# A change to a kernel

A Trainium2 kernel in raw Bass. Each change is traced through the code before it is run; then its result is given, and at the end why.

## The inputs

From the reference program:

~~~python
D_MODEL = 1024
BATCH = 1
SEQ = 1024
DEPTH = 2
GRID_W = 64
CTX_LEN = 256
EPS = 1e-6
NEG_INF = -1e30
HEAD_DIM = 64
N_Q_HEADS = (D_MODEL // 2) // HEAD_DIM
N_KV_HEADS = N_Q_HEADS // 4
Q_GROUP = N_Q_HEADS // N_KV_HEADS
WINDOW = 128
BLOCK = 128
ROPE_BASE = 10000.0
ATT_WIDTH = N_Q_HEADS * HEAD_DIM
KV_WIDTH = N_KV_HEADS * HEAD_DIM
GM_WIDTH = D_MODEL // 2
GM_GROUPS = 8
GM_GROUP_DIM = GM_WIDTH // GM_GROUPS
CHUNK = 128
Q_END = ATT_WIDTH
KV_END = Q_END + 2 * KV_WIDTH
IN_WIDTH = KV_END + 2 * GM_WIDTH
MIX_WIDTH = ATT_WIDTH + GM_WIDTH
POOL_SIZES = (2, 4, 8, 16)
POOL_GROUPS = len(POOL_SIZES)
POOL_GROUP_DIM = D_MODEL // POOL_GROUPS
D_FF_DENSE = 256 * ((8 * D_MODEL // 3 + 255) // 256)
N_EXPERTS = 8
TOP_K = 2
D_FF_EXPERT = 7 * D_MODEL // 2
N_EVEN = (DEPTH + 1) // 2
N_ODD = DEPTH // 2
kernel_name = "hybrid_window_gmlp_pool_moe_dit"
_drawn_inputs = setup_inputs
def setup_inputs(seed: int = 0) -> dict:
    key = jax.random.key(seed)
    ks = jax.random.split(key, 24)
    D = D_MODEL
    f32 = jnp.float32
    nrm = lambda k, shp, s: jax.random.normal(k, shp, f32) * s
    return {
        "x": nrm(ks[0], (BATCH, SEQ, D), 1.0),
        "c": nrm(ks[1], (BATCH, D), 1.0),
        "ctx": nrm(ks[2], (BATCH, CTX_LEN, D), 1.0),
        "c_ctx": nrm(ks[3], (D,), 1.0),
        "w_ada": nrm(ks[4], (DEPTH, D, 6 * D), D ** -0.5),
        "b_ada": nrm(ks[5], (DEPTH, 6 * D), 0.02),
        "w_in": nrm(ks[6], (N_EVEN, D, IN_WIDTH), D ** -0.5),
        "attn_sink": nrm(ks[7], (N_EVEN, N_Q_HEADS), 1.0),
        "gm_gain": 1.0 + nrm(ks[8], (N_EVEN, GM_WIDTH), 0.1),
        "gm_w_s": nrm(ks[9], (N_EVEN, GM_GROUPS, CHUNK, CHUNK), CHUNK ** -0.5),
        "gm_b_s": 1.0 + nrm(ks[10], (N_EVEN, GM_GROUPS, CHUNK), 0.1),
        "w_out": nrm(ks[11], (N_EVEN, MIX_WIDTH, D), MIX_WIDTH ** -0.5),
        "ffn_w_gate": nrm(ks[12], (N_EVEN, D, D_FF_DENSE), D ** -0.5),
        "ffn_w_up": nrm(ks[13], (N_EVEN, D, D_FF_DENSE), D ** -0.5),
        "ffn_w_down": nrm(ks[14], (N_EVEN, D_FF_DENSE, D), D_FF_DENSE ** -0.5),
        "pool_w": nrm(ks[15], (N_ODD, POOL_GROUPS, POOL_GROUP_DIM, POOL_GROUP_DIM), POOL_GROUP_DIM ** -0.5),
        "pool_scale": 1.0 + nrm(ks[16], (N_ODD, D), 0.1),
        "router_w": nrm(ks[17], (N_ODD, D, N_EXPERTS), D ** -0.5),
        "moe_w_gate": nrm(ks[18], (N_ODD, N_EXPERTS, D, D_FF_EXPERT), D ** -0.5),
        "moe_w_up": nrm(ks[19], (N_ODD, N_EXPERTS, D, D_FF_EXPERT), D ** -0.5),
        "moe_w_down": nrm(ks[20], (N_ODD, N_EXPERTS, D_FF_EXPERT, D), D_FF_EXPERT ** -0.5),
        "final_gain": 1.0 + nrm(ks[21], (D,), 0.1),
    }
def setup_inputs(seed=0):
    import zlib
    import numpy as np
    out = dict(_drawn_inputs(seed))
    spreads = {}
    factors = {'attn_sink': 31.127}
    for name, (base, spread) in spreads.items():
        noise = np.random.default_rng([zlib.crc32(name.encode()), seed]).standard_normal(out[name].shape)
        drawn = base * np.exp(spread * noise) if base else spread * noise
        out[name] = __import__('jax').numpy.asarray(drawn.astype(out[name].dtype))
    for name, factor in factors.items():
        out[name] = (out[name] * factor).astype(out[name].dtype)
    return out
~~~

## The kernel

This version passes the check below. Parts that the changes do not touch are left out, as marked.

~~~python
from contextlib import ExitStack
import numpy as np
import concourse.bass as bass
from concourse import mybir
P = 128
D = 1024
SEQ = 1024
CTX_LEN = 256
DEPTH = 2
GRID_W = 64
EPS = 1e-6
NEG_INF = -1e30
HEAD = 64
# ... lines 14 to 30 left out
TX = SEQ // P
TC = CTX_LEN // P
# ... lines 33 to 35 left out
TILES_PASS = TOKENS // P
EARLY_TILES = 3
# ... lines 38 to 43 left out
def constants():
    f = np.float32
    out = {"ident": np.eye(P, dtype=f), "ones": np.ones((P, P), f)}
    axis = HEAD // 2
# ... lines 48 to 78 left out
    def sem(name):
        used.append(nc.alloc_semaphore(f"{phase}_{name}"))
        return used[-1]
    ctx.callback(clear)
    return sem
def modulation_phase(nc, mod, dram, keep, first_load):
# ... lines 85 to 87 left out
    with ctx:
        def sb(n, s, d=F):
            return ctx.enter_context(nc.sbuf_tensor(f"mod_{n}", s, d))
# ... lines 91 to 95 left out
        sem = phase_semaphores(nc, ctx, "mod")
# ... lines 97 to 104 left out
        square = sb("square", [P, D])
# ... lines 106 to 113 left out
        small_ld, x_ld = sem("small_ld"), [sem(f"x_ld{i}") for i in range(3)]
# ... lines 115 to 117 left out
        squared, rooted, inverted, normed, eps_ok = (sem(n) for n in ("squared", "rooted", "inverted", "normed", "eps_ok"))
        turned, whole, rounded, split = sem("turned"), sem("whole"), sem("rounded"), sem("split")
        CHUNKS = 2 * D // 512
        GROUPS = [(0, 4, 0), (4, 4, 0), (TX, TC, 2)]
        block = ctx.enter_context(nc.Block())
        @block.sync
        def _(sp):
            sp.dma_start(c_col[:, 0, :], mod["c"].rearrange("a (k p) -> p (a k)", p=P)).then_inc(small_ld, 16)
            sp.dma_start(c_col[:, 1, :], mod["c_ctx"].rearrange("(k p) -> p k", p=P)).then_inc(small_ld, 16)
            sp.dma_start(keep["ident"][:, :], dram["ident"]).then_inc(small_ld, 16)
            x_tiles = mod["x"].rearrange("a (t p) d -> p (a t) d", p=P)
            def load_w(n):
                s = slice(n * 512, (n + 1) * 512)
                sp.dma_start(w_sb[n % WBUF][:, :, :], mod["w_ada"][0, :, s].rearrange("(k p) f -> p k f", p=P))\
                  .then_inc(w_ld[n % WBUF], 16)
                sp.dma_start(b_sb[n % WBUF][:, :], mod["b_ada"][0, s].partition_broadcast(P)).then_inc(w_ld[n % WBUF], 16)
            for n in range(WBUF):
                load_w(n)
            sp.dma_start(x_sb[:, 0:4, :], x_tiles[:, 0:4, :]).then_inc(x_ld[0], 16)
            sp.wait_ge(wide_out, 1)
            load_w(WBUF)
            sp.dma_start(x_sb[:, 4:TX, :], x_tiles[:, 4:TX, :]).then_inc(x_ld[1], 16)
            sp.dma_start(x_sb[:, TX:TX + TC, :], mod["ctx"].rearrange("a (t p) d -> p (a t) d", p=P)).then_inc(x_ld[2], 16)
            first_load(sp)
# ... lines 142 to 181 left out
        def _(act):
            act.wait_ge(small_ld, 48)
            act.activation(c_silu[:, :, :], c_col[:, :, :], ACT.Silu).then_inc(silu, 1)
            act.wait_ge(eps_ok, 1)
            for g, (first, tiles, _) in enumerate(GROUPS):
                act.wait_ge(x_ld[g], 16)
                for t in range(first, first + tiles):
                    if t:
                        act.wait_ge(squared, t)
                    act.activation(square[:, :], x_sb[:, t, :], ACT.Square, accum_out=sums[:, t:t + 1]).then_inc(squared, 1)
                act.wait_ge(squared, first + tiles)
                act.activation(root[:, first:first + tiles], sums[:, first:first + tiles], ACT.Sqrt, scale=1.0 / D,
                               bias=eps[:, 0:1]).then_inc(rooted, 1)
            act.wait_ge(col_out, CHUNKS)
            i = 0
            for first, tiles, col in GROUPS:
                w = tiles * P
                for k in range(KD):
                    act.wait_ge(turned, i + 1)
                    if i >= 2:
                        act.wait_ge(split, i - 1)
                    act.activation(x_full[:, i % 2, 0:w], turn_ps[i % 3][:, 0:w], ACT.Identity,
                                   scale=keep["attn_cols"][:, col, k:k + 1], bias=keep["attn_cols"][:, col + 1, k:k + 1])\
                       .then_inc(whole, 1)
                    act.wait_ge(whole, i + 1)
                    act.activation(keep["x_hi"][:, k, first * P:first * P + w], x_full[:, i % 2, 0:w], ACT.Copy)\
                       .then_inc(rounded, 1)
                    i += 1
        @block.vector
        def _(dve):
# ... lines 212 to 231 left out
            def normalize(g):
                first, tiles, _ = GROUPS[g]
# ... lines 234 to 254 left out
def projection_phase(nc, w_in, w_ada, dram, keep):
# ... lines 256 to 258 left out
    with ctx:
        def sb(n, s, d=F):
            return ctx.enter_context(nc.sbuf_tensor(f"proj_{n}", s, d))
# ... lines 262 to 266 left out
        sem = phase_semaphores(nc, ctx, "proj")
        W = 256
# ... lines 269 to 278 left out
        square = sb("square", [P, W])
# ... lines 280 to 286 left out
        summed, pick_ok, vec_mm, vec_out = (sem(n) for n in ("summed", "pick_ok", "vec_mm", "vec_out"))
        tab_ld, raw_ld = sem("tab_ld"), [sem(f"raw_ld{i}") for i in range(2)]
        rounded, split, mm, turned, turned_out, ready, chain, squared = (
# ... lines 290 to 302 left out
        block = ctx.enter_context(nc.Block())
        @block.sync
        def _(sp):
            rows = w_in.rearrange("a (k p) f -> p (a k) f", p=P)
            for i, piece in enumerate(PIECES):
                if i >= 2:
                    sp.wait_ge(mm, last_unit[i - 2] + 1)
                to, done = raw[i % 2], raw_ld[i % 2]
                at = {"q0": 0, "q1": W, "kv": Q_END, "u0": KV_END, "u1": KV_END + W, "v0": KV_END + 2 * W,
                      "v1": KV_END + 3 * W}[piece]
                if i > 0:
                    sp.dma_start(to[:, :, :], rows[:, :, at:at + W]).then_inc(done, 16)
                if i == 0:
                    sp.dma_start(cos[:, :, :], dram["cos"].rearrange("(t p) f -> p t f", p=P)).then_inc(tab_ld, 16)
                    sp.dma_start(sin[:, :, :], dram["sin"].rearrange("(t p) f -> p t f", p=P)).then_inc(tab_ld, 16)
# ... lines 318 to 406 left out
        def _(dve):
            chain_n = [0]
            def link(ins):
                chain_n[0] += 1
                ins.then_inc(chain, 1)
                dve.wait_ge(chain, chain_n[0])
# ... lines 413 to 447 left out
            for u, (i, t) in enumerate(UNITS):
# ... lines 449 to 463 left out
                if PIECES[i] != "kv":
                    rotate(u, t, 4)
                    whole = with_cos[:, :].rearrange("p (h f) -> p h f", h=4)
# ... lines 467 to 475 left out
                whole = with_cos[:, 0:P].rearrange("p (h f) -> p h f", h=2)
# ... lines 477 to 484 left out
        def _(pool):
            pool.memset(keep["pick"][:, :], 0.0).then_inc(pick_ok, 1)
            pool.wait_ge(pick_ok, 1)
            pool.memset(keep["pick"][:, VEC_ROWS - 1:VEC_ROWS], 1.0).then_inc(pick_ok, 1)
            for j in range(MOD_LOADS):
                layer, vec = REST_VECTORS[j // 2]
                if j >= 2:
                    pool.wait_ge(summed, (j - 1) * KD // 2)
                rows = slice(j % 2 * D // 2, (j % 2 + 1) * D // 2)
                pool.dma_start(w_mod[j % 2][:, :, :], w_ada[layer, rows, vec * D:(vec + 1) * D].rearrange("(k p) f -> p k f", p=P))\
                    .then_inc(w_mod_ld[j % 2], 16)
            pool.wait_ge(vec_out, 1)
            pool.wait_ge(turned_out, len(turns))
def attention_phase(nc, sink, w_ada, dram, keep):
# ... lines 499 to 501 left out
    with ctx:
        def sb(n, s, d=F):
            return ctx.enter_context(nc.sbuf_tensor(f"att_{n}", s, d))
        def ps(n, s):
            return ctx.enter_context(nc.psum_tensor(f"att_{n}_ps", s, F))
        sem = phase_semaphores(nc, ctx, "att")
# ... lines 508 to 513 left out
        w_mod_ld, summed = [sem(f"w_mod_ld{i}") for i in range(2)], sem("summed")
# ... lines 515 to 526 left out
        ld, made, scored, chain, minus_ok, exp_ok = (sem(n) for n in ("ld", "made", "scored", "chain", "minus", "exp"))
        turned, copied, valued, scaled, inverse_ok, written = (
# ... lines 529 to 534 left out
        block = ctx.enter_context(nc.Block())
        @block.sync
        def _(sp):
            sp.dma_start(prob[0][:, 0:3 * P], dram["mask"]).then_inc(ld, 16)
            sp.dma_start(sinks[:, :], sink[0, :].partition_broadcast(P)).then_inc(ld, 16)
            def load_mod(j):
                layer, vec = VECTORS[j // 2]
                if j >= 2:
                    sp.wait_ge(summed, (j - 1) * KD // 2)
                rows = slice(j % 2 * D // 2, (j % 2 + 1) * D // 2)
                sp.dma_start(w_mod[j % 2][:, :, :], w_ada[layer, rows, vec * D:(vec + 1) * D].rearrange("(k p) f -> p k f", p=P))\
                  .then_inc(w_mod_ld[j % 2], 16)
            for j in range(2 * len(VECTORS)):
                load_mod(j)
        @block.tensor
        def _(pe):
# ... lines 551 to 578 left out
            def value(g, quarter):
# ... lines 580 to 587 left out
                tiles = [(j, TX + j) for j in range(TC)] + [(TC + j, first // P + j) for j in range((last - first) // P)]
# ... lines 589 to 605 left out
        def _(dve):
            chain_n = [0]
            def link(ins):
                chain_n[0] += 1
                ins.then_inc(chain, 1)
                dve.wait_ge(chain, chain_n[0])
# ... lines 612 to 656 left out
        def _(act):
            act.wait_ge(ld, 32)
            act.activation(ident_r[:, :], keep["ident"][:, :], ACT.Copy).then_inc(made, 1)
            act.activation(mask_r[:, :], prob[0][:, 0:3 * P], ACT.Copy).then_inc(made, 1)
            def exps(s):
                n, h = STEPS[s]
                first, last, _ = band(n)
                b, less, keys = s % 3, minus[n % 2][:, h:h + 1], last - first + CTX
                act.wait_ge(minus_ok, s + 1)
                if s >= PROBS:
                    act.wait_ge(turned, s - PROBS + 1)
                act.activation(sink_exp[b][:, :], sinks[:, h:h + 1], ACT.Exp, bias=less)
                act.activation(prob[s % PROBS][:, 0:keys], score_ps[s % 2][:, FAR:FAR + keys], ACT.Exp, bias=less,
                               accum_out=sums[b][:, :]).then_inc(exp_ok, 1)
            def copy_turned(s):
                n, h = STEPS[s]
                first, last, _ = band(n)
                g, h, keys = s // GROUP, s % GROUP, last - first + CTX
                act.wait_ge(turned, s + 1)
                if g >= 2:
                    act.wait_ge(valued, g - 1)
                act.activation(prob_t[g % 2][:, 0:keys // P, h, :],
                               turn_ps[:, FAR:FAR + keys].rearrange("p (a q) -> p a q", q=P), ACT.Copy).then_inc(copied, 1)
            S = len(STEPS)
            for s in range(S + 3):
                if s >= 3:
                    copy_turned(s - 3)
                if s < S:
                    exps(s)
        @block.gpsimd
        def _(pool):
            for s, (n, h) in enumerate(STEPS):
                first, last, _ = band(n)
                row = prob[s % PROBS][:, 0:last - first + CTX]
                pool.wait_ge(inverse_ok, s + 1)
                pool.tensor_scalar(row, row, inverse[s % 3][:, 0:1], None, ALU.mult).then_inc(scaled, 1)
def mixer_output_phase(nc, b_ada, gm, ffn_w, dram, keep):
# ... lines 694 to 696 left out
    with ctx:
        def sb(n, s, d=F):
            return ctx.enter_context(nc.sbuf_tensor(f"mix_{n}", s, d))
# ... lines 700 to 704 left out
        sem = phase_semaphores(nc, ctx, "mix")
        GM = D // 2
# ... lines 707 to 717 left out
        gain = sb("gain", [P, GM])
# ... lines 719 to 733 left out
        w_s_ld, gain_ld, vec_ld, bias_ld, x_ld = sem("w_s_ld"), sem("gain_ld"), sem("vec_ld"), sem("bias_ld"), [sem(f"x_ld{i}") for i in range(2)]
# ... lines 735 to 737 left out
        w_turned, w_copied, summed, rooted, rstd_ok, v_ok, mixed, gm_ok = (
            sem(n) for n in ("w_turned", "w_copied", "summed", "rooted", "rstd_ok", "v_ok", "mixed", "gm_ok"))
        turned, cat_rounded, cat_split, y_mm, y_read, x_ok, squared, s_root, s_rstd, x_normed = (
# ... lines 741 to 750 left out
        block = ctx.enter_context(nc.Block())
        x_tiles = gm["x"].rearrange("a (t p) d -> (a t) p d", p=P)
        @block.sync
        def _(sp):
# ... lines 755 to 757 left out
            for b in range(BLOCKS):
                k = slice(b * KB, (b + 1) * KB)
                sp.dma_start(w_raw[:, k, :], blocks[:, k, :]).then_inc(w_ld[b], 16)
                if b == 0:
                    at = 0
                    for layer, vectors in ((0, range(2, 6)), (1, range(6))):
                        rows = b_ada[layer, vectors[0] * D:(vectors[-1] + 1) * D].rearrange("(r d) -> r d", d=512)
# ... lines 765 to 790 left out
        def _(pool):
            pool.memset(first[:, :, :], 0.0).then_inc(made, 1)
            pool.wait_ge(made, 1)
            pool.memset(first[0:1, 0, :], 1.0)
            pool.memset(first[0:2, 1, :], 1.0).then_inc(made, 1)
            pool.wait_ge(made, 2)
            pool.memset(first[0:1, 1, :], 0.0).then_inc(made, 1)
# ... lines 798 to 992 left out
def pool_phase(nc, pool_scale, ident, dram, keep):
# ... lines 994 to 996 left out
    with ctx:
        def sb(n, s, d=F):
            return ctx.enter_context(nc.sbuf_tensor(f"pool_{n}", s, d))
# ... lines 1000 to 1004 left out
        sem = phase_semaphores(nc, ctx, "pool")
# ... lines 1006 to 1017 left out
        square = [sb(f"square{i}", [P, D])[:, :] for i in range(2)]
# ... lines 1019 to 1027 left out
        mod_ld, out_ld, added = (sem(n) for n in ("mod_ld", "out_ld", "added"))
        x_st = keep["pool_stored"]
        x_ld = [sem(f"x_ld{t}") for t in range(TX)]
        squared, rooted, ready = ([sem(f"{n}{i}") for i in range(2)] for n in ("squared", "rooted", "ready"))
        h_rounded, h_split, tables_ok, band_ok = sem("h_rounded"), sem("h_split"), sem("tables_ok"), sem("band_ok")
        chain, eps_ok, scaled_ok, h_ok, diffed, copied, y_mm, y_read, x_ok, normed = (
            sem(n) for n in ("chain", "eps_ok", "scaled_ok", "h_ok", "diffed", "copied", "y_mm", "y_read", "x_ok", "normed"))
        block = ctx.enter_context(nc.Block())
        @block.sync
        def _(sp):
            for t in (*range(READY, TX), *range(READY)):
                sp.dma_start(x[:, t, :], dram["x2"][t * P:(t + 1) * P, :]).then_inc(x_ld[t], 16)
                if t == READY:
                    for i, to in enumerate((shift, scale)):
                        sp.dma_start(to[:, :], dram["pool_mod"][i, :].partition_broadcast(P)).then_inc(mod_ld, 16)
            sp.dma_start(gate[:, :], dram["pool_mod"][2, :].partition_broadcast(P)).then_inc(out_ld, 16)
            sp.dma_start(scales[:, :], pool_scale[0, :].partition_broadcast(P)).then_inc(out_ld, 16)
            for t in range(TX):
                sp.wait_ge(normed, t + 1)
                sp.dma_start(dram["x3"][t * P:(t + 1) * P, :], x[:, t, :]).then_inc(x_st, 16)
                sp.dma_start(dram["xn"][t * P:(t + 1) * P, :], x_norm[:, t, :]).then_inc(x_st, 16)
# ... lines 1049 to 1099 left out
        def _(act):
            def sum_squares(which, t):
                i = which * TX + t
                n = t if which else t - READY
                if n:
                    act.wait_ge(squared[which], n)
                act.activation(square[which], x[:, t, :], ACT.Square, accum_out=sums[:, i:i + 1]).then_inc(squared[which], 1)
                act.wait_ge(squared[which], n + 1)
                act.activation(root[:, i:i + 1], sums[:, i:i + 1], ACT.Sqrt, scale=1.0 / D, bias=eps[:, 0:1]).then_inc(rooted[which], 1)
# ... lines 1109 to 1129 left out
            def norm(t):
                act.wait_ge(x_ok, t + 1)
                sum_squares(1, t)
                act.wait_ge(ready[1], t + 1)
# ... lines 1134 to 1140 left out
            act.wait_ge(eps_ok, 1)
# ... lines 1142 to 1156 left out
        def _(dve):
            chain_n = [0]
            def link(ins):
                chain_n[0] += 1
                ins.then_inc(chain, 1)
                dve.wait_ge(chain, chain_n[0])
            def norm(which, t):
                i = which * TX + t
                n = t if which else t - READY
                dve.wait_ge(rooted[which], n + 1)
                dve.reciprocal(rstd[:, i:i + 1], root[:, i:i + 1]).then_inc(ready[which], 1)
                dve.wait_ge(ready[which], n + 1)
# ... lines 1169 to 1176 left out
            def add_dense(t):
                dve.wait_ge(x_ld[t], 16)
# ... lines 1179 to 1182 left out
            dve.memset(eps[:, :], EPS).then_inc(eps_ok, 1)
# ... lines 1184 to 1195 left out
            for t in range(TX):
# ... lines 1197 to 1202 left out
                if t == 0:
                    dve.wait_ge(out_ld, 32)
                if t < READY:
                    dve.wait_ge(x_ld[t], 16)
# ... lines 1207 to 1219 left out
def routing_phase(nc, router_w, dram, keep):
    F, I = mybir.dt.float32, mybir.dt.int32
    ACT, ALU, AX = mybir.ActivationFunctionType, mybir.AluOpType, mybir.AxisListType
    ctx = ExitStack()
    with ctx:
        def sb(n, s, d=F):
            return ctx.enter_context(nc.sbuf_tensor(f"route_{n}", s, d))
# ... lines 1227 to 1231 left out
        sem = phase_semaphores(nc, ctx, "route")
        E = N_EXPERTS
        router = sb("router", [P, KD, E])
        before = sb("before", [P, P])
# ... lines 1236 to 1246 left out
        either = sb("either", [P, TX, E])
# ... lines 1248 to 1259 left out
        M = MAX_PASSES_PAD
        started, ended, here, part, counts = (sb(n, [P, M, E]) for n in ("started", "ended", "here", "part", "counts"))
# ... lines 1262 to 1279 left out
        ld, turned, h_ok, logit_mm, chain, exp_ok, either_ok, ranked, placed, listed = (
            sem(n) for n in ("ld", "turned", "h_ok", "logit_mm", "chain", "exp_ok", "either_ok", "ranked",
                             "placed", "listed"))
        gap_ok, logit_t_mm, logit_t_out, router_ld = (sem(n) for n in ("gap_ok", "logit_t_mm", "logit_t_out", "router_ld"))
        block = ctx.enter_context(nc.Block())
        @block.sync
        def _(sp):
            sp.dma_start(router[:, :, :], router_w.rearrange("a (k p) e -> p (a k) e", p=P)).then_inc(router_ld, 16)
            for to, name in ((before[:, :], "before"), (ones[:, :], "ones"), (keep["tokens"][:, :], "tokens")):
                sp.dma_start(to, dram[name]).then_inc(ld, 16)
            sp.dma_start(expert_of[:, :], dram["count_up"][0:E].partition_broadcast(P)).then_inc(ld, 16)
            sp.dma_start(pass_of[:, :], dram["count_up"][0:M].partition_broadcast(P)).then_inc(ld, 16)
            sp.dma_start(width_of[:, :], dram["width_starts"].partition_broadcast(P)).then_inc(ld, 16)
            sp.dma_start(half_of[:, :], dram["half_starts"].partition_broadcast(P)).then_inc(ld, 16)
            sp.dma_start(spare_starts[:, :], dram["spare_starts"].partition_broadcast(P)).then_inc(ld, 16)
            sp.dma_start(lanes[:, :], dram["lanes"].partition_broadcast(P)).then_inc(ld, 16)
            sp.dma_start(tile_starts[:, :], dram["tile_starts"].partition_broadcast(P)).then_inc(ld, 16)
            sp.wait_ge(keep["pool_stored"], 32 * TX)
        @block.tensor
        def _(pe):
# ... lines 1300 to 1323 left out
            pe.wait_ge(ld, 16 * 10)
# ... lines 1325 to 1334 left out
        def _(act):
            for i in range(2 * KD):
                k = i % KD
                act.wait_ge(turned, i + 1)
                act.activation(h[i][:, :], turn_ps[i % 3][:, :], ACT.Identity, scale=keep["moe_cols"][:, 0, k:k + 1],
                               bias=keep["moe_cols"][:, 1, k:k + 1]).then_inc(h_ok, 1)
            act.wait_ge(gap_ok, 1)
            act.activation(gap_exp[:, :], gap[:, :], ACT.Exp).then_inc(exp_ok, 1)
        @block.vector
        def _(dve):
            chain_n = [0]
            def link(ins):
                chain_n[0] += 1
                ins.then_inc(chain, 1)
                dve.wait_ge(chain, chain_n[0])
# ... lines 1350 to 1355 left out
            dve.wait_ge(ld, 16 * 10)
# ... lines 1357 to 1389 left out
            link(dve.tensor_scalar(small["gap2"][:, :], small["half"][:, :], float(-ROUND), float(TOKENS), ALU.mult, ALU.add))
            link(dve.tensor_tensor(small["gap2"][:, :], small["gap2"][:, :], small["over"][:, :], ALU.mult))
            link(dve.tensor_scalar(small["room"][:, :], small["gap2"][:, :], -1.0, float(TOKENS), ALU.mult, ALU.add))
# ... lines 1393 to 1397 left out
            link(dve.tensor_tensor(picked[:, :, :], picked[:, :, :], over_tiles(small["gap2"][:, :]), ALU.mult))
            link(dve.tensor_tensor(ranks[:, :, :], ranks[:, :, :], picked[:, :, :], ALU.add))
            link(dve.scalar_tensor_tensor(slots[:, :, :], over_tiles(starts[:, :]), float(TOKENS), ranks[:, :, :],
                                          ALU.mult, ALU.add))
            for i in range(TOP_K):
                link(dve.tensor_tensor(picked[:, :, :], slots[:, :, :], chosen[i][:, :, :], ALU.mult))
# ... lines 1404 to 1410 left out
            link(dve.scalar_tensor_tensor(lane_no[:, :], tile_no[:, :], float(-P), slot_row, ALU.mult, ALU.add))
            dve.tensor_tensor(in_tile[:, :, 1, :], hot[:, :, :],
                              keep["weight"][:, :, :].rearrange("p i t -> p (i t)").unsqueeze(2).to_broadcast([P, M2, L]), ALU.mult)
# ... lines 1414 to 1418 left out
            dve.tensor_tensor(in_tile[:, :, 0, :], in_tile[:, :, 0, :], hot[:, :, :], ALU.mult)
# ... lines 1420 to 1426 left out
            link(dve.tensor_tensor(part[:, :, :], by_expert(starts[:, :]), by_pass, ALU.subtract))
            dve.tensor_tensor(here[:, :, :], started[:, :, :], ended[:, :, :], ALU.mult)
            link(dve.tensor_tensor(counts[:, :, :], part[:, :, :], by_expert(small["room"][:, :]), ALU.mult))
            link(dve.tensor_tensor(counts[:, :, :], counts[:, :, :], by_expert(chose), ALU.add))
            link(dve.tensor_tensor(counts[:, :, :], counts[:, :, :], by_expert(small["room"][:, :]), ALU.min))
            link(dve.tensor_tensor(counts[:, :, :], counts[:, :, :], here[:, :, :], ALU.mult))
            dve.reduce_sum(count[:, :], counts[:, :, :], AX.X)
            link(dve.tensor_tensor(part[:, :, :], here[:, :, :], by_expert(expert_of[:, :]), ALU.mult))
            dve.reduce_sum(table_f[:, 0, :], part[:, :, :], AX.X)
            link(dve.tensor_tensor(above[:, :, :], count[:, :].unsqueeze(2).to_broadcast([P, M, len(WIDTHS)]),
                                   width_of[:, :].unsqueeze(1).to_broadcast([P, M, len(WIDTHS)]), ALU.is_gt))
            link(dve.reduce_sum(table_f[:, 1, :], above[:, :, :], AX.X))
            link(dve.tensor_copy(table_f[:, 0, M - 1:M], ends[:, E - 1:E]))
            dve.tensor_copy(keep["table"][:, :, :], table_f[0:1, :, :])
            dve.wait_ge(listed, 1)
# ... lines 1442 to 1448 stand in the diff
    with ctx:
# ... lines 1450 to 1500 stand in the diff
                act.wait_ge(squared, t + 1)
# ... lines 1502 to 1514 stand in the diff
    passes, C = shape
    gate_w, up_w, down_w = weights
    ctx = ExitStack()
    with ctx:
        def sb(n, s, d=F):
            return ctx.enter_context(nc.sbuf_tensor(f"{name}_{n}", s, d))
        def ps(n):
            return ctx.enter_context(nc.psum_tensor(f"{name}_{n}", [P, TOKENS], F))
        def in_place(n, s):
            raw = nc.alloc_sbuf_tensor_at(f"{name}_raw_{n}", s, F, offset=nc.sbuf_base)
            return sb(n, s, R), raw
        sem = phase_semaphores(nc, ctx, name)
# ... lines 1527 to 1552 left out
        x_loaded, all_stored = (sem(n) for n in ("x_ld", "all_st"))
# ... lines 1554 to 1572 left out
        def wait_stored(eng, p, t):
            if table is not None or p:
                eng.wait_ge(y_stored[t], p * 16 + S0)
# ... lines 1576 to 1580 left out
        block = ctx.enter_context(nc.Block())
# ... lines 1582 to 1651 left out
        def _(sp):
# ... lines 1653 to 1667 left out
            def expert_of(p):
                if table is None:
                    return 0
                return sp.value_load(table[0:1, 0, bass.ds(p, 1)], min_val=0, max_val=gate_w.shape[0] - 1)
# ... lines 1672 to 1688 left out
        def _(pool):
# ... lines 1690 to 1699 left out
            def load_pooled():
                pool.memset(pooled["early_eps"][:, :], EPS).then_inc(pool_ready, 1)
                for t in range(TILES_PASS):
                    pool.wait_ge(y_stored[t], 16)
                    if t >= 2:
                        pool.dma_start(y_out[:, t, :], pool_mod[t - 2, :].partition_broadcast(P)).then_inc(pool_mod_ld, 16)
# ... lines 1706 to 1708 left out
            def scatter_result(p):
                pool.wait_ge(u_done, (p + 1) * C * FB + 1 + U0)
                for t in range(TILES_PASS):
# ... lines 1712 to 1715 left out
                    pool.sem_inc(scattered, 1)
                    results.add(pool, t, y_out[:, t, :]).then_inc(y_stored[t], 16)
            def name_rows(p):
                for t in range(TILES_PASS):
                    pool.wait_ge(y_stored[t], p * 16 + S0)
                results.name_rows(pool, p).then_inc(weighed, 1)
                pool.wait_ge(weighed, p + 1)
            def last_pass(p):
                name_rows(p)
# ... lines 1725 to 1731 stand in the diff
            def one_pass(p):
                if table is not None:
                    name_rows(p)
                if has_next(p):
                    fetch(p + 1)
                if aside and p == 0:
                    for to, rows in aside:
                        pool.dma_start(to, rows).then_inc(aside_ld, 16)
                if table is not None:
                    scatter_result(p)
# ... lines 1742 to 1745 left out
            if table is not None:
# ... lines 1747 to 1749 left out
                for t, rows in enumerate(results.spare_rows):
                    pool.dma_start(rows, y_out[0:1, t, :]).then_inc(y_stored[t], 16)
            if table is None:
                for stored in early["x_st"]:
                    pool.wait_ge(stored, X_STORED)
                each_pass(pool, one_pass)
            else:
                with pool.Fori(0, passes - 1) as p:
                    follows = pool.value_load(table[0:1, 1, bass.ds(p + 1, 1)], min_val=0, max_val=len(WIDTHS))
# ... lines 1759 to 1765 left out
        def _(pe):
# ... lines 1767 to 1788 left out
            def hidden(p, c, par, width, narrow):
# ... lines 1790 to 1792 left out
                for f in range(FB):
                    for bank, w_hi, w_lo, split, freed, done in (
# ... lines 1795 to 1802 left out
                        last.then_inc(done, 1)
# ... lines 1804 to 1820 left out
            def turn_result(p, width, narrow):
                tiles = -(-width // P)
                if narrow:
                    pe.wait_ge(y_whole, p + 1)
                for t in range(tiles):
# ... lines 1826 to 1828 left out
                    for half in range(2):
# ... lines 1830 to 1836 left out
                        last.then_inc(y_turned, KD - (2 * tiles - 1) if final else 1)
# ... lines 1838 to 1916 left out
        def _(act):
            act.sem_inc(silu_done, H0)
            act.sem_inc(y_left, O0)
            def round_up(n, par, raw, hi, loaded, rounded, freed, count):
                act.wait_ge(freed, count)
                act.wait_ge(loaded[par], (n - par) * 8 + 16)
# ... lines 1923 to 1966 left out
            def pass_of_few(p, load_width):
                act.wait_ge(y_turned, p * KD + T0)
                act.dma_start(gate_all, gate_row.partition_broadcast(P)).then_inc(gate_loaded, 16)
# ... lines 1970 to 1984 left out
            def one_pass(p, width, narrow, load_width):
# ... lines 1986 to 2028 left out
                tiles = -(-width // P)
                for t in range(TILES_PASS):
                    if t < tiles:
# ... lines 2032 to 2035 left out
                        act.activation(y_out[:, t, 0:D // 2], y_ps[2 * t % 4][:, :], ACT.Copy, scale=weight_at(t))\
                           .then_inc(y_left, TILES_PASS - tiles + 1 if t == tiles - 1 else 1)
# ... lines 2038 to 2051 left out
        def _(dve):
# ... lines 2053 to 2084 left out
            def whole(p, c, f, width, narrow):
# ... lines 2086 to 2099 left out
            def add(p, c, db, cols, first=False):
# ... lines 2101 to 2106 left out
                else:
                    dve.wait_ge(y_added, (n - 1) * KD + db + 1 + A0)
                    dve.scalar_tensor_tensor(y_t[:, db, 0:cols], y_ps[db % 4][:, 0:cols], gate,
                                             y_t[:, db, 0:cols], ALU.mult, ALU.add).then_inc(y_added, 1)
# ... lines 2111 to 2114 left out
            def whole_few(p, c, par):
# ... lines 2116 to 2118 left out
                dve.tensor_tensor(gated, gated, g_ps[par][:, CHUNK_FF:2 * CHUNK_FF], ALU.mult).then_inc(h_whole, FB)
# ... lines 2120 to 2149 left out
            def one_pass(p, width, narrow, load_width):
# ... lines 2151 to 2155 left out
                def step(c, par, share=2, rest_next=True):
# ... lines 2157 to 2173 left out
                    if share == 1:
                        dve.wait_ge(y_turned, p * KD + T0)
                        if early is not None and p == 0:
                            for stored in early["x_st"]:
                                dve.wait_ge(stored, X_STORED)
# ... lines 2179 to 2225 left out
                tiles = -(-width // P)
                for t in range(tiles):
# ... lines 2228 to 2231 left out
                    dve.tensor_scalar(y_out[:, t, D // 2:D], y_ps[(2 * t + 1) % 4][:, :], weight_at(t), None, ALU.mult)\
                       .then_inc(y_right, TILES_PASS - tiles + 1 if t == tiles - 1 else 1)
# ... lines 2234 to 2245 left out
def backbone(nc, a, tables, out):
    F, R, I = mybir.dt.float32, mybir.dt.float32r, mybir.dt.int32
    dram = dict(tables)
    for name, shape, dtype in (("pool_mod", [4, D], F), ("x2", [SEQ, D], F), ("x3", [SEQ + TOKENS, D], F),
                               ("xn", [SEQ + TOKENS, D], F)):
        dram[name] = nc.dram_tensor(f"scratch_{name}", shape, dtype).ap()
    outer = ExitStack()
    with outer:
        outer.enter_context(nc.allow_non_contiguous_dma(reason="small vectors and tables, one number to a partition"))
        def sb(stack, n, s, d=F):
            return stack.enter_context(nc.sbuf_tensor(n, s, d))
        keep = {
            "ident": sb(outer, "ident", [P, P]),
            "ffn_cols": sb(outer, "ffn_cols", [P, 3, KD]),
            "moe_cols": sb(outer, "moe_cols", [P, 3, KD]),
            "weight": sb(outer, "weight", [P, TOP_K, TX]),
            "token_of": sb(outer, "token_of", [P, LISTED_TILES], I),
            "weight_of": sb(outer, "weight_of", [P, LISTED_TILES]),
            "row_now": sb(outer, "row_now", [P, TILES_PASS], I),
# ... lines 2265 to 2269 left out
        picked = outer.enter_context(nc.semaphore("picked"))
        gathered = outer.enter_context(nc.semaphore("gathered"))
        named = outer.enter_context(nc.semaphore("named"))
        keep["x_st"] = [outer.enter_context(nc.semaphore(f"x_st{i}")) for i in range(2)]
        keep["ffn_first_ld"] = outer.enter_context(nc.semaphore("ffn_first_ld"))
        right, right_short, left, tokens_side = ExitStack(), ExitStack(), ExitStack(), ExitStack()
        with left:
            keep["attn_cols"] = left.enter_context(nc.sbuf_tensor("attn_cols", [P, 4, KD], F))
            keep["c_silu"] = left.enter_context(nc.sbuf_tensor("c_silu", [P, 2, KD], F))
            with right:
                with tokens_side:
# ... lines 2281 to 2284 left out
                    keep["first_ld"] = outer.enter_context(nc.semaphore("first_ld"))
# ... lines 2286 to 2314 left out
        def tile_rows(y):
            return lambda p, t: y[bass.ds((p * TILES_PASS + t) * P, P), :]
# ... lines 2317 to 2320 left out
        with pooling:
            keep["dense_rows"] = sb(pooling, "dense_rows", [P, TILES_PASS, D])
            keep["pool_stored"] = pooling.enter_context(nc.semaphore("pool_stored"))
# ... lines 2324 to 2329 left out
            for name, shape in (("pool_band", [P, groups, 3, P]),
                                ("pool_weights", [P, groups, wide // P, wide])):
                keep[name] = sb(pooling, name, shape)
# ... lines 2333 to 2346 left out
        def slot_tile(pool, p, t, to):
            if t == 0:
                pool.tensor_copy(keep["token_now"][:, :], keep["token_of"][:, bass.ds(p * TILES_PASS, TILES_PASS)]).then_inc(picked, 1)
                pool.wait_ge(picked, p + 1)
            pool.sem_inc(gathered, 1)
            rows = bass.IndirectOffsetOnAxis(ap=keep["token_now"][:, t:t + 1], axis=0)
            if type(p) is int:
                return pool.indirect_dma_start(to, None, dram["xn"], rows)
            return pool.indirect_dma_start(to, None, dram["xn"][0:SEQ, :], rows, bounds_check=SEQ - 1, oob_is_err=False)
        class results:
            weight_now = keep["weight_now"]
            spare_rows = [dram["x3"][SEQ + t:SEQ + t + 1, :] for t in range(TILES_PASS)]
            @staticmethod
            def name_rows(pool, p):
                here = bass.ds(p * TILES_PASS, TILES_PASS)
                pool.tensor_copy(keep["row_now"][:, :], keep["token_of"][:, here]).then_inc(named, 1)
                pool.wait_ge(named, p + 1)
                return pool.tensor_copy(keep["weight_now"][:, :], keep["weight_of"][:, here])
            @staticmethod
            def take(pool, t, to):
                pool.sem_inc(gathered, 1)
# ... lines 2368 to 2376 stand in the diff
                                               rows, None, bounds_check=SEQ - 1, oob_is_err=False, compute_op=mybir.AluOpType.add)
# ... lines 2378 to 2387 stand in the diff
def kernel(**inputs):
    import concourse.bacc as bacc
    from concourse.bass_utils import run_bass_kernel_spmd
    nc = bacc.Bacc("TRN2", target_bir_lowering=False, num_devices=1, dynamic_dma_scratch_size=8192)
    arrays, aps, tables = {}, {}, {}
    def declare(name, a):
        arrays[name] = a
        return nc.dram_tensor(name, a.shape, mybir.dt.from_np(a.dtype), kind="ExternalInput").ap()
    for name in _INS:
        aps[name] = declare(f"in_{name}", np.ascontiguousarray(inputs[name]))
# ... lines 2398 to 2402 left out
    return r.results[0]["out"]
~~~

## The check

Each version is built for the chip and then run in the instruction-level simulator with its race detector on. The run must end, and the outputs must be finite and agree with the reference within bounds. A version can fail by a data race, a semaphore race, a deadlock, NaN or inf, wrong values, a read of memory that it has not written, or a refusal by the build. The simulator fills memory that was never written with NaN and refuses most reads of bytes that still belong to an earlier tile. The race detector takes semaphore waits and drains, with what follows from them, as order. Queue order serves between TensorE's matmuls and transposes, except in the row-tile case below; on another engine it does not order a compute instruction's write after an earlier compute instruction's read, whatever the distance. It also counts as data races, when nothing orders them, two engines on one PSUM bank and 32-partition quadrant, reads included; two matmuls from different row tiles of one tiling mode into one bank and quadrant; and two Pool instructions in which different Q7 cores both read or both write the same 16 partitions, the cores being counted from each operand's start partition. A wait on an engine's compute instruction covers its earlier compute instructions. Most reads of SBUF or PSUM bytes last written under another tensor's name are refused, padding included.

## Change 1, to the kernel above

~~~diff
--- before.py
+++ after.py
@@ -1442,7 +1442,7 @@
             dve.scalar_tensor_tensor(keep["token_of"][:, :], list_ps[:, 0:LISTED_TILES], token_f[:, 0:1], spare_starts[:, :],
                                      ALU.add, ALU.add)
             dve.tensor_copy(keep["weight_of"][:, :], list_ps[:, LISTED_TILES:2 * LISTED_TILES])
-def output_phase(nc, final_gain, dram, keep, out):
+def output_phase(nc, keep, out):
     F, I = mybir.dt.float32, mybir.dt.int32
     ACT, ALU = mybir.ActivationFunctionType, mybir.AluOpType
     ctx = ExitStack()
@@ -1450,51 +1450,31 @@
         def sb(n, s, d=F):
             return ctx.enter_context(nc.sbuf_tensor(f"out_{n}", s, d))
         sem = phase_semaphores(nc, ctx, "out")
-        EARLY = keep["out_early"].shape[1]
-        N = TX + TILES_PASS
-        gain = sb("gain", [P, D])
-        late = sb("late", [P, TX - EARLY, D])
+        N = TILES_PASS
+        gain = keep["out_gain"]
         square = [sb(f"square{i}", [P, D]) for i in range(2)]
         sums, root, rstd = (sb(n, [P, N]) for n in ("sums", "root", "rstd"))
         eps, warm = sb("eps", [P, 1]), sb("warm", [P, 1])
-        ld, eps_ok, squared, rooted, ready, done = (sem(n) for n in ("ld", "eps_ok", "squared", "rooted", "ready", "done"))
-        x_ld = keep["early_ld"] + [sem(f"x_ld{t}") for t in range(EARLY, TX)]
-        stored, summed, written = sem("stored"), sem("summed"), sem("written")
-        x = ([keep["out_early"][:, t, :] for t in range(EARLY)] + [late[:, t, :] for t in range(TX - EARLY)]
-             + [keep["moe_y"][:, t, :] for t in range(TILES_PASS)])
+        eps_ok, squared, rooted, ready, done, summed, written = (
+            sem(n) for n in ("eps_ok", "squared", "rooted", "ready", "done", "summed", "written"))
+        x = [keep["moe_y"][:, t, :] for t in range(N)]
         block = ctx.enter_context(nc.Block())
-        def wait_row(eng, t):
-            if t < TX:
-                eng.wait_ge(x_ld[t], 16)
-            else:
-                eng.wait_ge(summed, t - TX + 1)
-        @block.sync
-        def _(sp):
-            sp.dma_start(gain[:, :], final_gain.partition_broadcast(P)).then_inc(ld, 16)
-            for t in range(EARLY, TX):
-                sp.dma_start(x[t], dram["x3"][t * P:(t + 1) * P, :]).then_inc(x_ld[t], 16)
-            rows = out.rearrange("a (t p) d -> (a t) p d", p=P)
-            for t in range(TX):
-                sp.wait_ge(done, t + 1)
-                sp.dma_start(rows[t], x[t]).then_inc(stored, 16)
-            sp.wait_ge(stored, 16 * TX)
         @block.gpsimd
         def _(pool):
-            for t in range(TILES_PASS):
-                pool.tensor_tensor(x[TX + t], x[TX + t], keep["moe_rows"][:, t, :], ALU.add).then_inc(summed, 1)
-            pool.wait_ge(stored, 16 * TX)
+            for stored in keep["out_st"]:
+                pool.wait_ge(stored, 16 * TX // 2)
             whole = out.rearrange("a s d -> (a s) d")
-            for t in range(TILES_PASS):
-                pool.wait_ge(done, TX + t + 1)
-                pool.indirect_dma_start(whole, bass.IndirectOffsetOnAxis(ap=keep["row_now"][:, t:t + 1], axis=0), x[TX + t], None,
+            for t in range(N):
+                pool.wait_ge(done, t + 1)
+                pool.indirect_dma_start(whole, bass.IndirectOffsetOnAxis(ap=keep["row_now"][:, t:t + 1], axis=0), x[t], None,
                                         bounds_check=SEQ - 1, oob_is_err=False).then_inc(written, 16)
-            pool.wait_ge(written, 16 * TILES_PASS)
+            pool.wait_ge(written, 16 * N)
         @block.scalar
         def _(act):
             act.wait_ge(eps_ok, 1)
             act.activation(warm[:, :], eps[:, :], ACT.Sqrt)
             for t in range(N):
-                wait_row(act, t)
+                act.wait_ge(summed, t + 1)
                 if t >= 2:
                     act.wait_ge(squared, t - 1)
                 act.activation(square[t % 2][:, :], x[t], ACT.Square, accum_out=sums[:, t:t + 1]).then_inc(squared, 1)
@@ -1502,13 +1482,19 @@
                 act.activation(root[:, t:t + 1], sums[:, t:t + 1], ACT.Sqrt, scale=1.0 / D, bias=eps[:, 0:1]).then_inc(rooted, 1)
         @block.vector
         def _(dve):
+            def add_rows(t):
+                dve.tensor_tensor(x[t], x[t], keep["moe_rows"][:, t, :], ALU.add).then_inc(summed, 1)
             dve.memset(eps[:, :], EPS).then_inc(eps_ok, 1)
-            dve.wait_ge(ld, 16)
+            dve.wait_ge(keep["gain_ld"], 16)
+            add_rows(0)
+            add_rows(1)
             for t in range(N):
                 dve.wait_ge(rooted, t + 1)
                 dve.reciprocal(rstd[:, t:t + 1], root[:, t:t + 1]).then_inc(ready, 1)
                 dve.wait_ge(ready, t + 1)
                 dve.scalar_tensor_tensor(x[t], x[t], rstd[:, t:t + 1], gain[:, :], ALU.mult, ALU.mult).then_inc(done, 1)
+                if t + 2 < N:
+                    add_rows(t + 2)
 def expert_mlp_phase(nc, name, shape, weights, columns, ident, rows_of, y_rows, table, aside=None, gate_row=None, results=None, y_out=None, x_rows=None, early=None, pooled=None, x2=None, pool_mod=None):
     F, R = mybir.dt.float32, mybir.dt.float32r
     ACT, ALU, AX = mybir.ActivationFunctionType, mybir.AluOpType, mybir.AxisListType
@@ -1725,7 +1711,7 @@
                 pool.wait_ge(x_turned, p * KD + X0)
                 for t in range(TILES_PASS):
                     results.take(pool, t, x_rows[:, t, :]).then_inc(x_loaded, 16)
-                results.load_early(pool)
+                results.finish_rows(pool)
                 for t in range(TILES_PASS):
                     pool.wait_ge(y_left, p * TILES_PASS + t + 1 + O0)
                     pool.wait_ge(y_right, p * TILES_PASS + t + 1 + O0)
@@ -2368,9 +2354,52 @@
                 return pool.indirect_dma_start(to, None, dram["x3"][0:SEQ, :], bass.IndirectOffsetOnAxis(ap=keep["row_now"][:, t:t + 1], axis=0),
                                                bounds_check=SEQ - 1, oob_is_err=False)
             @staticmethod
-            def load_early(pool):
-                for t, loaded in enumerate(keep["early_ld"]):
-                    pool.dma_start(keep["out_early"][:, t, :], dram["x3"][t * P:(t + 1) * P, :]).then_inc(loaded, 16)
+            def finish_rows(pool):
+                ALU = mybir.AluOpType
+                tiles, square, gain = keep["out_early"][:, 0:2, :], keep["out_early"][:, 2, :], keep["out_gain"]
+                mean, guess, part = (keep["out_norm"][:, i * TX:(i + 1) * TX] for i in range(3))
+                whole = out.rearrange("a (t p) d -> (a t) p d", p=P)
+                chain_n = [0]
+                def link(ins):
+                    chain_n[0] += 1
+                    ins.then_inc(keep["out_chain"], 1)
+                    pool.wait_ge(keep["out_chain"], chain_n[0])
+                def load(n):
+                    if n >= TX + 2:
+                        pool.wait_ge(keep["out_st"][n % 2], 16 * ((n - TX - 2) // 2 + 1))
+                    t = n % TX
+                    pool.dma_start(tiles[:, n % 2, :], dram["x3"][t * P:(t + 1) * P, :]).then_inc(keep["out_ld"][n % 2], 16)
+                pool.dma_start(gain[:, :], a["final_gain"].partition_broadcast(P)).then_inc(keep["gain_ld"], 16)
+                load(0)
+                load(1)
+                for t in range(TX):
+                    x = tiles[:, t % 2, :]
+                    pool.wait_ge(keep["out_ld"][t % 2], 16 * (t // 2 + 1))
+                    link(pool.tensor_tensor(square, x, x, ALU.mult))
+                    load(t + 2)
+                    width = D // 2
+                    while width > 1:
+                        link(pool.tensor_tensor(square[:, 0:width], square[:, 0:width], square[:, width:2 * width], ALU.add))
+                        width //= 2
+                    link(pool.tensor_tensor(mean[:, t:t + 1], square[:, 0:1], square[:, 1:2], ALU.add))
+                link(pool.tensor_scalar(mean, mean, 1.0 / D, EPS, ALU.mult, ALU.add))
+                link(pool.tensor_copy(part, mean.bitcast(mybir.dt.int32)))
+                link(pool.tensor_scalar(part, part, -0.5, float(0x5F3759DF), ALU.mult, ALU.add))
+                link(pool.tensor_copy(guess.bitcast(mybir.dt.int32), part))
+                for _ in range(4):
+                    link(pool.tensor_tensor(part, guess, guess, ALU.mult))
+                    link(pool.tensor_tensor(part, part, mean, ALU.mult))
+                    link(pool.tensor_scalar(part, part, -0.5, 1.5, ALU.mult, ALU.add))
+                    link(pool.tensor_tensor(guess, guess, part, ALU.mult))
+                pool.wait_ge(keep["gain_ld"], 16)
+                for t in range(TX):
+                    x = tiles[:, t % 2, :]
+                    pool.wait_ge(keep["out_ld"][t % 2], 16 * ((t + TX) // 2 + 1))
+                    link(pool.tensor_scalar(x, x, guess[:, t:t + 1], None, ALU.mult))
+                    link(pool.tensor_tensor(x, x, gain[:, :], ALU.mult))
+                    pool.dma_start(whole[t], x).then_inc(keep["out_st"][t % 2], 16)
+                    if t and t + 1 < TX:
+                        load(TX + t + 1)
             @staticmethod
             def add(pool, t, rows):
                 return pool.indirect_dma_start(dram["x3"][0:SEQ, :], bass.IndirectOffsetOnAxis(ap=keep["row_now"][:, t:t + 1], axis=0),
@@ -2378,10 +2407,14 @@
         experts = tuple(w.rearrange("a e r c -> (a e) r c") for w in (a["moe_w_gate"], a["moe_w_up"], a["moe_w_down"]))
         keep["moe_rows"], keep["moe_y"] = (sb(outer, n, [P, TILES_PASS, D]) for n in ("moe_rows", "moe_y"))
         keep["out_early"] = sb(outer, "out_early", [P, EARLY_TILES, D])
-        keep["early_ld"] = [outer.enter_context(nc.semaphore(f"early_ld{t}")) for t in range(EARLY_TILES)]
+        keep["out_gain"] = sb(outer, "out_gain", [P, D])
+        keep["out_norm"] = sb(outer, "out_norm", [P, 3 * TX])
+        keep["out_ld"] = [outer.enter_context(nc.semaphore(f"out_ld{i}")) for i in range(2)]
+        keep["out_st"] = [outer.enter_context(nc.semaphore(f"out_st{i}")) for i in range(2)]
+        keep["gain_ld"], keep["out_chain"] = (outer.enter_context(nc.semaphore(n)) for n in ("gain_ld", "out_chain"))
         expert_mlp_phase(nc, "moe", (MAX_PASSES, FF_EXPERT // CHUNK_FF), experts, keep["moe_cols"], keep["ident"], slot_tile,
                          None, keep["table"], None, dram["pool_mod"][3, :], results, keep["moe_y"], x_rows=keep["moe_rows"])
-        output_phase(nc, a["final_gain"], dram, keep, out)
+        output_phase(nc, keep, out)
 _INS = ["x", "c", "ctx", "c_ctx", "w_ada", "b_ada", "w_in", "attn_sink", "gm_gain", "gm_w_s", "gm_b_s", "w_out",
         "ffn_w_gate", "ffn_w_up", "ffn_w_down", "pool_w", "pool_scale", "router_w",
         "moe_w_gate", "moe_w_up", "moe_w_down", "final_gain"]
~~~

### Trace

1. The diff, hunk by hunk.
 - `output_phase` loses `final_gain` and `dram`. The `late` and `gain` tensors, the sync block and `x_ld`/`stored` go. `N` becomes `TILES_PASS`, and `x` is only `moe_y`.
 - Its Pool block now waits on `out_st` and scatters. The Pool adds move to DVE as `add_rows`.
 - DVE waits on `keep["gain_ld"]` and calls `add_rows` two tiles ahead.
 - `last_pass` calls `results.finish_rows(pool)` in place of `load_early`.
 - `finish_rows` uses `out_early` (two row slots, one square), `out_gain`, `out_norm`, and semaphores `out_ld`, `out_st`, `gain_ld`, `out_chain`. It normalizes all eight x3 tiles and stores them to `out`.
 - Outer allocations: `out_gain` (4096 B), `out_norm` (96 B), six semaphores in place of three.

2. Names and shapes. `out_early` is `[P, 3, D]`, so `[:, 0:2, :]` and `[:, 2, :]` are inside it. `out_norm` is 24 wide: mean 0:8, guess 8:16, part 16:24. `out`, `a`, `keep` and `dram` are names of `backbone`, reachable from a static method. They are assigned before the expert phase is traced.

3. Are the slots of the first loop safe? Loads 0 and 1 go to slots 0 and 1. At t=0 the wait is `out_ld[0]` 16, then `square = x*x` is linked, which waits for completion, and then load(2) refills slot 0. At t=3 the wait is `out_ld[1]` 32 (loads 1 and 3), and load(5) follows. At t=6 the wait is `out_ld[0]` 64, then load(8), which is tile 0. At t=7 load(9) is tile 1. Neither 8 nor 9 reaches `n >= TX + 2`, so no store is awaited, and none exists yet. Each refill follows the completed read of its slot.

4. Can a wait on `out_ld` be met by other increments? The Trainium skill's DMA page warns that two DMAs in flight on one semaphore can fill each other's count. Load(2) is issued only after `out_ld[0] >= 16`, so one load per semaphore is in flight at any time. The same holds for every later pair in this loop.

5. Second loop.
 - t=0: `out_ld[0] >= 16*(8//2+1) = 80`. Loads 0, 2, 4, 6, 8 give 80. Two linked multiplies, a store raising `out_st[0]`, no load.
 - t=1: `out_ld[1] >= 80`, from loads 1, 3, 5, 7, 9. The store raises `out_st[1]`. load(10) waits `out_st[0] >= 16`, which is store 0 landed, then puts tile 2 in slot 0.
 - t=2: `out_ld[0] >= 96`, load 10. After its store, load(11) waits `out_st[1] >= 16`.
 - t=5: `out_ld[1] >= 112`, from loads 11 and 13 beyond the first 80. load(14) waits `out_st[0] >= 16*(4//2+1) = 48`, from stores 0, 2, 4.
 - t=6: `out_ld[0] >= 128`, load 14, the eighth on that semaphore. load(15) waits `out_st[1] >= 48`, from stores 1, 3, 5.
 - t=7: 128, load 15, then the store, no load.
 Store 2 cannot be in flight beside store 0, because load(10) already waited for store 0. Final counts are 64 each, equal to `16 * TX // 2`. No deadlock and no mixed counts.

6. Pool dependencies inside the arithmetic. The GPSIMD page says that completion of one Pool instruction does not hold back the next. Every compute instruction goes through `link`, which waits for its own count on `out_chain`. For one tile there is 1 product, 9 halvings (512 down to 2) and 1 final add, so 11 links. Over the whole helper that is 88, then 4, 16 and 16, making 124. At the last halving, `width` is 2 and sums columns 0:2 with 2:4, and then columns 0 and 1 form the mean. All 1024 columns are counted. All operands start at partition 0, so each core keeps its own partitions.

7. Is the inverse root right? `mean/D + EPS` matches the old Sqrt input. The int32 view converts to fp32 with rounding at about 1e9, an error of tens of units, harmless in a seed. `-0.5*i + 0x5F3759DF` is positive and below 2^31, then goes back to int32 and is reread as fp32. The seed is within a few percent, and four Newton steps reach fp32 rounding. Each step is `g*(1.5 - 0.5*m*g*g)`, which the four lines compute. The mean is at least EPS, so no infinity arises. Whether `bitcast` exists on this slice is a builder matter; its use is of a 4-byte to 4-byte view, with nothing printed against it.

8. Does the x3 read race with scatter-adds? `last_pass` calls `name_rows(p)` first, and this waits `y_stored[t] >= p*16 + S0` for each tile, covering adds of earlier passes. The last pass scatters nothing into x3. `take` and `load` only read. The rows therefore lack only the last pass's contribution, and step 10 shows that being supplied.

9. Could `finish_rows` run twice, so that absolute counts are met early? The call sites are in left-out lines. `last_pass` stands for the final pass and its `name_rows` waits `weighed >= p + 1`, one increment per pass. `chain_n` starts at zero at each tracing, so alternative branches are sound if exactly one runs. No other engine's printed wait names the new semaphores before the output phase, so the long Pool work delays but does not block. Afterwards Pool waits for `y_left` and `y_right`, raised independently of `finish_rows`.

10. Output phase. Pool waits both `out_st` at 64, then the scatters write over rows of `out`. The plain stores have landed, so the write-after-write on DRAM is ordered. Out-of-range rows are skipped by `bounds_check=SEQ - 1`. Final waits cover `written`, and the stores were covered before.

11. DVE and ACT there. `add_rows(0)`, `add_rows(1)` raise `summed` to 2. ACT waits `summed >= t+1`, squares, and raises `rooted`. DVE waits `rooted >= t+1`, which follows both its own add and ACT's read, so the in-place multiply is ordered against both. `add_rows(t+2)` touches another tile. Every tile index up to N-1 is added, so ACT never starves. `ready` guards `rstd`. The `square` buffer reuse keeps its `squared` wait.

12. Who orders the gathers into `moe_rows` before DVE reads them? `take` raises `x_loaded`, and no printed line of `last_pass` waits on it; the lines that might do so are left out. The old Pool add in the next phase needed that completion as well, and the move to DVE adds a need for the order to cross the phase boundary. Pool waits on `y_left`/`y_right` likewise must cross it, since DVE reads columns written by ACT. The phase boundary between Blocks carries such order for `moe_cols` and the other kept tensors. This stays a small open risk.

13. Removed waits. `ld` and `x_ld` waits go with their DMAs. The gain load is awaited through `gain_ld` on Pool before its use and on DVE at 16. `wait_row` is replaced by `summed`. Pool's wait on the sync block's `stored` is replaced by its waits on `out_st`.

14. Space. The output phase shrinks by 24 KiB; the expert phase grows by 4192 B per partition. Its total cannot be formed from the printed lines, so a refusal cannot be excluded.

15. Weighing. No fault is found. The riskiest new access is the slot refill under a store, closed by `pool.wait_ge(keep["out_st"][n % 2], 16 * ((n - TX - 2) // 2 + 1))`; next is the overwrite of `out`, closed by the wait for `16 * TX // 2`. Remaining doubt lies in SBUF space and the unseen `x_loaded` wait. The forecast is a pass.

Verdict before the run: it passes the check (chance of passing: 82 in 100).

### Result

The version passed the check. It also gave the right result on a Trainium2 chip.

## Why change 1 passed

A near version failed with a semaphore race:

~~~text
SemaphoreRace: Pool (I-10687) waits for semaphore $111 out_st >= 16, which can be met by Pool (I-10679) (incremented it to 16) and also by Pool (I-10685) (incremented it to 32): on hardware the wait may pass after either.
~~~

From that version to this one:

~~~diff
--- before.py
+++ after.py
@@ -1462,5 +1462,6 @@
         @block.gpsimd
         def _(pool):
-            pool.wait_ge(keep["out_st"], 16 * TX)
+            for stored in keep["out_st"]:
+                pool.wait_ge(stored, 16 * TX // 2)
             whole = out.rearrange("a s d -> (a s) d")
             for t in range(N):
@@ -2366,5 +2367,5 @@
                 def load(n):
                     if n >= TX + 2:
-                        pool.wait_ge(keep["out_st"], 16 * (n - TX - 1))
+                        pool.wait_ge(keep["out_st"][n % 2], 16 * ((n - TX - 2) // 2 + 1))
                     t = n % TX
                     pool.dma_start(tiles[:, n % 2, :], dram["x3"][t * P:(t + 1) * P, :]).then_inc(keep["out_ld"][n % 2], 16)
@@ -2397,5 +2398,5 @@
                     link(pool.tensor_scalar(x, x, guess[:, t:t + 1], None, ALU.mult))
                     link(pool.tensor_tensor(x, x, gain[:, :], ALU.mult))
-                    pool.dma_start(whole[t], x).then_inc(keep["out_st"], 16)
+                    pool.dma_start(whole[t], x).then_inc(keep["out_st"][t % 2], 16)
                     if t and t + 1 < TX:
                         load(TX + t + 1)
@@ -2410,5 +2411,6 @@
         keep["out_norm"] = sb(outer, "out_norm", [P, 3 * TX])
         keep["out_ld"] = [outer.enter_context(nc.semaphore(f"out_ld{i}")) for i in range(2)]
-        keep["gain_ld"], keep["out_st"], keep["out_chain"] = (outer.enter_context(nc.semaphore(n)) for n in ("gain_ld", "out_st", "out_chain"))
+        keep["out_st"] = [outer.enter_context(nc.semaphore(f"out_st{i}")) for i in range(2)]
+        keep["gain_ld"], keep["out_chain"] = (outer.enter_context(nc.semaphore(n)) for n in ("gain_ld", "out_chain"))
         expert_mlp_phase(nc, "moe", (MAX_PASSES, FF_EXPERT // CHUNK_FF), experts, keep["moe_cols"], keep["ident"], slot_tile,
                          None, keep["table"], None, dram["pool_mod"][3, :], results, keep["moe_y"], x_rows=keep["moe_rows"])
~~~

The easiest place to break is the second loop of `finish_rows`, where `load(TX + t + 1)` refills a slot whose store may still be reading it. At t=1, stores 0 and 1 are both issued before `load(10)` needs store 0 alone. The near version counted both on one `out_st`. The message shows its wait for 16 could be met by either of two increments, likely store 0 (I-10679) or store 1 (I-10685). After store 1 alone, slot 0 could be overwritten under store 0, except where the packets of store 0 and `load(10)` share a ring.

Here `then_inc(keep["out_st"][t % 2], 16)` gives each slot its own count, and `load` waits `16 * ((n - TX - 2) // 2 + 1)` on that slot. That is 16, 16, 32, 32, 48, 48 for loads 10 to 15. The next store on a semaphore is issued only after the earlier one on it has landed, so each value has one meaning. The closing wait is 64 on each semaphore, four stores each.

The deciding rule is behind the message: where the increments are equal, as the 16 of each store here, an increment that a wait did not count races with it when it is ordered neither after the wait nor after the increments that the wait counted. The DMA page's remedy is one semaphore for each in-flight slot. The same split guards the loads through `out_ld`, and `link` orders the Pool arithmetic.

The trace in hindsight. The forecast was right. Step 5 decided it: it showed that "Store 2 cannot be in flight beside store 0", which is what the near version's single count could not use. Recounted and correct: the load waits 80, 96, 112, 128; the store waits 16 to 48; 124 links. Step 14's "shrinks by 24 KiB" (24,576 B) is a rounded figure that covers `gain` and `late`. With the three narrower statistics tensors the phase's own tensors lose 24,672 B, and 20,480 B net once the kept 4,192 B is counted. Step 9 (one call site) and step 12 (order of the `moe_rows` gathers across the phase boundary) rested on left-out lines. The pass settles the space, the `bitcast`, and any race or hang in the simulator.

To carry over. When DMA stores from two alternating slots can be in flight together and a refill waits on one of them, check that every increment which the wait does not count is ordered after the wait or after the increments that it counts. A semaphore for each slot gives this when the next store on it is issued only after that wait.
